# A change to a kernel

A Trainium2 kernel in raw Bass. Each change is traced through the code before it is run; then its result is given, and at the end why.

## The inputs

From the reference program:

~~~python
D_MODEL = 1024
BATCH = 1
SEQ = 512
DEPTH = 2
DEC_BATCH = 8
DEC_SEQ = 1
PAST_LEN = 512
PAGE_SIZE = 128
M_HEADS = 4
M_HEAD_DIM = 128
G_HEADS = 4
G_KEY_DIM = 64
G_VAL_DIM = 128
G_GATE_RANK = 16
G_GATE_TAU = 16.0
A_HEADS = 8
A_QK_DIM = 64
A_V_DIM = 128
CHUNK = 64
Q_BLOCK = 128
FFN_HIDDEN = 2816
CONV_WIDTH = 3
NORM_EPS = 1e-6
N_REC_LAYERS = (DEPTH + 1) // 2
N_ATT_LAYERS = DEPTH // 2
M_W = M_HEADS * M_HEAD_DIM
GK_W = G_HEADS * G_KEY_DIM
GV_W = G_HEADS * G_VAL_DIM
REC_IN_SIZES = (M_W, M_W, M_W, M_W, M_HEADS, M_HEADS, GK_W, GK_W, GV_W, GV_W, G_GATE_RANK)
REC_IN_W = sum(REC_IN_SIZES)
REC_OUT_W = M_W + GV_W
A_QK_W = A_HEADS * 2 * A_QK_DIM
A_V_W = A_HEADS * A_V_DIM
ATT_IN_W = 2 * A_QK_W + A_V_W
kernel_name = 'hybrid_mlstm_gla_diffattn_convffn_step'
~~~

The reference program's inputs, by name, type and shape:

~~~text
x_prompt: float32 [1, 512, 1024]
x_sample: float32 [8, 1, 1024]
state_mlstm_C: float32 [1, 8, 4, 128, 128]
state_mlstm_n: float32 [1, 8, 4, 128]
state_mlstm_m: float32 [1, 8, 4]
state_gla_S: float32 [1, 8, 4, 64, 128]
state_ffn_conv: float32 [2, 8, 2, 2816]
cache_k: float32 [1, 40, 128, 8, 128]
cache_v: float32 [1, 40, 128, 8, 128]
page_table: int32 [8, 4]
norm_mix_g: float32 [2, 1024]
norm_ffn_g: float32 [2, 1024]
rec_w_in: float32 [1, 1024, 3608]
rec_b_mgate: float32 [1, 8]
rec_w_gate_up: float32 [1, 16, 256]
rec_b_gate: float32 [1, 256]
rec_m_norm_g: float32 [1, 128]
rec_g_norm_g: float32 [1, 128]
rec_w_out: float32 [1, 1024, 1024]
att_w_in: float32 [1, 1024, 3072]
att_q_norm_g: float32 [1, 64]
att_k_norm_g: float32 [1, 64]
att_lambda_q1: float32 [1, 64]
att_lambda_k1: float32 [1, 64]
att_lambda_q2: float32 [1, 64]
att_lambda_k2: float32 [1, 64]
att_out_norm_g: float32 [1, 128]
att_w_out: float32 [1, 1024, 1024]
ffn_w_up: float32 [2, 1024, 2816]
ffn_w_gate: float32 [2, 1024, 2816]
ffn_conv_w: float32 [2, 3, 2816]
ffn_conv_b: float32 [2, 2816]
ffn_w_down: float32 [2, 2816, 1024]
~~~

## The kernel

This version passes the check below. Parts that the changes do not touch are left out, as marked.

~~~python
import math
from contextlib import ExitStack
import concourse.bass as bass
import numpy as np
from concourse import mybir
P = 128
D_MODEL, T, B = 1024, 512, 8
NT = T + B
HALF = NT // 2
KT = D_MODEL // P
M_HEADS, G_PAIRS, A_HEADS, A_QK = 4, 2, 8, 64
G_KEY = 64
# ... lines 13 to 19 left out
LC_G = 64
NC_G = T // LC_G
SUB = 16
# ... lines 23 to 31 left out
FIRST_SLABS = [28, 0, 4, 8, 12]
# ... lines 33 to 51 left out
    at, out = 0, {}
# ... lines 53 to 56 left out
class Steps:
    def __init__(self, sem, names):
        self.sem, self.names = sem, names.split()
        self.n = len(self.names)
    def at(self, name, r=0):
        return r * self.n + self.names.index(name) + 1
    def all(self, r):
        return r * self.n
def build(nc, a):
    F32, F32R, I32 = mybir.dt.float32, mybir.dt.float32r, mybir.dt.int32
    ALU, ACT, AX = mybir.AluOpType, mybir.ActivationFunctionType, mybir.AxisListType
    V, S, G, TE = nc.vector, nc.scalar, nc.gpsimd, nc.tensor
    ds = bass.ds
    ctx = ExitStack()
    with ctx:
# ... lines 72 to 79 left out
        def sem(name):
            return ctx.enter_context(nc.semaphore(name))
# ... lines 82 to 86 left out
        one = place("one", [P, 1], at=hold)
# ... lines 88 to 97 left out
        at = [norm_at]
        sq = place("sq", [P, 2, NT], at=at)
        rstd = place("rstd", [P, NT], at=at)
        hn = place("hn", [P, 2, NT], at=at)
        at = [region]
# ... lines 103 to 114 left out
        at = [work]
# ... lines 116 to 122 left out
        at = [work]
# ... lines 124 to 130 left out
        kv = place("kv", [P, B, P], at=at)
# ... lines 132 to 142 left out
        at = [region]
        lx = place("lx", [P, 8, SUB, SUB], at=at)
        dg = place("dg", [P, 4, 512], at=at)
        ke = place("ke", [P, NC_G, 3, 48], at=at)
        g_vt = place("g_vt", [64, 2, NC_G, P], at=at)
        g_s = place("g_s", [P, P], at=at)
        assert at[0] <= region + 16 * NT * 4, at[0] - region - 16 * NT * 4
        at = [work]
        log_a = place("log_a", [P, G_PAIRS, NT], at=at)
        bc = place("bc", [P, T], at=at)
        sub0 = place("sub0", [P, NC_G, 4], at=at)
        a_end = place("a_end", [P, NC_G], at=at)
        a_s = place("a_s", [P, B], at=at)
        g_qs = place("g_qs", [P, T], at=at)
        g_qd = place("g_qd", [P, T], at=at)
        g_kd = place("g_kd", [P, T], at=at)
        g_att = place("g_att", [64, 2, NC_G, LC_G], at=at)
        g_kdt = place("g_kdt", [64, NC_G, P], at=at)
        g_h = place("g_h", [P, 2, NT], at=at)
        assert at[0] <= norm_at, (at[0], norm_at)
        ln_t = g_h
        at = [region]
# ... lines 165 to 167 left out
        at = [region]
# ... lines 169 to 175 left out
        at = [region]
# ... lines 177 to 184 left out
        qs = place("qs", [P, A_HEADS, B], at=at)
        ks = place("ks", [P, A_HEADS, B], at=at)
# ... lines 187 to 210 left out
        qd = place("qd", [P, A_HEADS, P], at=at)
        at = [region]
# ... lines 213 to 217 left out
        ps = ctx.enter_context(nc.psum_tensor("ps", [P, 8, 512], F32))
# ... lines 219 to 221 left out
        def c_(name):
            for table, t in ((CONSTS, cst), (CONSTS_REC, crec), (CONSTS_ATT, catt)):
                cols = columns(table)[0]
                if name in cols:
                    return t[:, cols[name][0]:cols[name][1]]
        def half(bank, h):
            return ps[:, bank + h, 0:HALF]
        def pair(bank):
            return ps[:, bank:bank + 2, 0:HALF]
        def two(ap):
            return ap.rearrange("p (a t) -> p a t", a=2)
        IDENT, ONES = c_("ident"), c_("ones")
# ... lines 234 to 249 left out
        nA = Steps(sem("norm_act"), "sq0 sq1 sq2 sq3 sq4 sq5 sq6 sq7 lr rms hi0 hi1 hi2 hi3 hi4 hi5 hi6 hi7")
        nD = Steps(sem("norm_dve"), "n0 lo0 n1 lo1 n2 lo2 n3 lo3 n4 lo4 n5 lo5 n6 lo6 n7 lo7")
        nP = Steps(sem("norm_pe"), "s0 s1 s2 s3 s4 s5 s6 s7")
        gtD = Steps(sem("gate_dve"), "f i neg lf b m lfm ms ri a nm r20 r21 r22 r23 s0 s1 s2 mo0")
        gtA = Steps(sem("gate_act"), "exp ln acol")
        gtP = Steps(sem("gate_pe"), "acol")
        mP = Steps(sem("mlstm_pe"), "bc0 bc1 bc2 bcs scores vtr ktr num0 st0 num1 st1 num2 st2 num3 st3 kb qb dens ssq")
        mA = Steps(sem("mlstm_act"), "ws wi en e kt vt gate abs abs_s sq lr rms")
        mD = Steps(sem("mlstm_dve"), "em qw ve p cn0 cn1 cn2 cn3 nend den rden h vw kw nw ns nq kv cs cq hs dn rd hs2 t mix")
        hA, hD = Steps(sem("mlstm_out_act"), "hi"), Steps(sem("mlstm_out_dve"), "lo")
        mG = Steps(sem("mlstm_pool"), "dk cw dq")
        lP = Steps(sem("decay_pe"), "up")
        lA = Steps(sem("decay_act"), "exp ln")
# ... lines 263 to 275 stand in the diff
        NEXT = "sqq lrq rq kr sqk vr lrk rk vt ssq ssk vtr qn kn"
        def both(engine, names):
            last = " ".join(n for n in names.split() if n not in NEXT.split())
            return Steps(sem("att_" + engine), names), Steps(sem("last_" + engine), last)
        aP, zP = both("pe", "s0 qb s1 ssq t0 v0 s2 t1 v1 s3 t2 v2 t3 v3 st ssk sso mb vtr pv")
        aA, zA = both("act", "sqq ex0 qb ex1 lrq rq att0 ex2 att1 kr sqk ex3 att2 att3 sqo vr lrk rk lro ro se vt")
        aD, zD = both("dve", "m0 x0 nx0 r0 rc0 e0 a0 m1 x1 nx1 mul0 red0 r1 rc1 e1 a1 m2 x2 nx2 mul1 red1 r2 rc2 e2 a2 "
                      "m3 x3 nx3 mul2 red2 r3 rc3 e3 a3 mul3 red3 smax dmx qn kn msv sub mix oall lall")
        aG = Steps(sem("att_pool"), "qd ks vs")
        bP = Steps(sem("first_pe"), "sqs ssq ssk vtr")
        bA = Steps(sem("first_act"), "sqs lrs rqs sqq lrq rq kr sqk vr lrk rk vt")
        bD = Steps(sem("first_dve"), "qs qn kn")
        lamP = Steps(sem("lam_pe"), "sum")
        lamA = Steps(sem("lam_act"), "exp")
        lamD = Steps(sem("lam_dve"), "prod sub lam c0 c1 go")
        tP = Steps(sem("soft_pe"), "new ssq")
        tA = Steps(sem("soft_act"), "ex sq lr rms hi")
        tD = Steps(sem("soft_dve"), "zero new0 new1 newc mt d1 d2 l1 l2 r o1 v1 o2 o3 c1 a mix lo")
        eA = Steps(sem("heads_act"), "hi0 hi1 hi2")
        eD = Steps(sem("heads_dve"), "lo0 lo1 lo2")
        block = ctx.enter_context(nc.Block())
        def wait(eng, steps, name, r=0):
            eng.wait_ge(steps.sem, steps.at(name, r))
# ... lines 299 to 301 left out
        def _(sp):
# ... lines 303 to 326 left out
            for p in range(G_PAIRS):
                wait(sp, gA, "dgc3", p)
                wait(sp, gG, "za", p)
                for hh in range(2):
                    sp.dma_start(a["blocks"][p, hh].rearrange("(q m) x -> m q x", m=4),
                                 dg[hh::32, :, :]).then_inc(dg_out, 16)
                sp.wait_ge(dg_out, 32 * (p + 1))
                for j in range(4):
                    t = slice(SUB * j, SUB * (j + 1))
                    src = a["blocks"][p].rearrange("h (c j) (u s t) -> j u s h c t", c=NC_G, u=2, t=SUB)[j // 2, j % 2]
                    for hh in range(2):
                        sp.dma_start(g_att[t, hh, :, t], src[:, hh]).then_inc(diag_in, 16)
# ... lines 339 to 372 left out
        def _(pe):
            def multiply(name, hi, lo, i, s, bank, k_at, ks, first, last, ready=None):
                f = FIRST[name]
                buf = (f + s) % 2
# ... lines 377 to 443 left out
            for h in range(M_HEADS):
# ... lines 445 to 458 left out
                for bank, row in ((0, r_intra), (1, r_inter), (6, r_negm)):
                    TE.matmul(ps[:, bank, :], SEL[0:4, h, :], row[:, :], start=True, stop=True).then_inc(mP.sem, 1)
# ... lines 461 to 465 left out
                for bank, rows in ((5, v), (4, k)):
                    if bank == 4:
                        wait(pe, mA, "ws", h)
                    for c in range(NC_M):
                        ins = TE.transpose(ps[:, bank, c * P:(c + 1) * P], rows[:, c * P:(c + 1) * P], IDENT)
# ... lines 471 to 504 left out
                wait(pe, mA, "sq", h)
                wait(pe, mD, "kv", h)
                for n in range(2):
                    ins = TE.matmul(half(4, n), ONES, sq[:, 0, n * HALF:(n + 1) * HALF], start=True, stop=True)
                ins.then_inc(mP.sem, 1)
                part(5)
            pe.wait_ge(mD.sem, mD.all(M_HEADS))
            pe.wait_ge(drained, S_REC_IN)
            for p in range(G_PAIRS):
                for n in range(2):
                    ins = TE.matmul(half(2 * p, n), c_("w_gate_up")[64:80, p * P:(p + 1) * P],
                                    gates[64:80, n * HALF:(n + 1) * HALF], start=True, stop=True)
            ins.then_inc(lP.sem, 1)
# ... lines 518 to 531 stand in the diff
                ins.then_inc(gP.sem, 1)
                wait(pe, gA, "vt", p)
                wait(pe, gA, "kdt", p)
                for c in range(NC_G):
                    wait(pe, gD, f"xq{c}", p)
                    if c in (4, 6):
                        wait(pe, gA, f"dgc{c // 2 - 2}", p)
                    flat = lx[:, 4 * (c % 2):4 * (c % 2) + 4, :, :].rearrange("p b s t -> p (b s t)")
                    for m in range(2):
                        row = 32 * (2 * (c % 2) + m)
                        ins = TE.matmul(ps[row:row + 32, 2 + c // 2 % 2, :], c_("half_sum"), flat[:, 512 * m:512 * m + 512],
                                        start=True, stop=True)
                    ins.then_inc(gP.sem, 1)
                    for hh in range(2):
                        r = slice(64 * hh, 64 * hh + 64)
                        for j in range(1, 4):
                            at_ = c * LC_G + j * SUB
                            ins = TE.matmul(ps[0:SUB * j, 4 + hh, at_:at_ + SUB], ke[r, c, j - 1, 0:SUB * j],
                                            g_qs[r, at_:at_ + SUB], start=True, stop=True)
                    if c == NC_G - 1:
                        ins.then_inc(gP.sem, 1)
                    t = slice(c * LC_G, (c + 1) * LC_G)
                    if c:
# ... lines 555 to 561 stand in the diff
                        ins = TE.matmul(ps[r, c % 2, 0:P], g_kdt[:, c, r], g_vt[:, hh, c, :], start=True, stop=True)
                    ins.then_inc(gP.sem, 1)
                wait(pe, gG, "dv", p)
                wait(pe, gA, "dgc3", p)
                for n in range(2):
                    for hh, half_ones in ((0, c_("ones_lo")), (1, c_("ones_hi"))):
                        ins = TE.matmul(ps[:, 2 + n, :], half_ones,
                                        g_dv[:, hh, 4 * n:4 * n + 4, :].rearrange("p b v -> p (b v)"),
                                        start=hh == 0, stop=hh == 1)
                ins.then_inc(gP.sem, 1)
                wait(pe, gA, "at", p)
# ... lines 573 to 580 stand in the diff
                    r = slice(64 * hh, 64 * hh + 64)
                    for b in range(B):
                        ins = TE.matmul(ps[:, hh, 256 + b:257 + b], g_ss[r, b, :], z[r, 16 + p, T + b:T + b + 1],
                                        start=True, stop=True)
# ... lines 585 to 592 stand in the diff
            pe.wait_ge(gD.sem, gD.all(G_PAIRS))
            project("rec_out", S_OUT)
            norm(1, 0, FIRST["rec_out"] + 5)
            project("ffn0", S_FFN, 1)
            wait(pe, fD, "lo", FT - 1)
# ... lines 598 to 604 left out
            HALVES = c_("ones_half")
            def sums(bank, n, steps):
                for g in range(2):
                    ins = TE.matmul(half(bank, g), HALVES, sq3[:, n, g * HALF:(g + 1) * HALF], start=True, stop=True)
                ins.then_inc(steps.sem, 1)
            def v_rows(steps):
                for c in range(4):
                    ins = TE.transpose(ps[:, 0, c * P:(c + 1) * P], vn[:, c * P:(c + 1) * P], IDENT)
                ins.then_inc(steps.sem, 1)
# ... lines 614 to 625 left out
            def head(h, u, r_=None, first=False, last=False):
# ... lines 627 to 654 left out
                if first:
                    wait(pe, bA, "vt")
# ... lines 657 to 764 left out
        def _(act):
            LN_EXP = "natural_log_exp_and_others"
            def rsqrt(out, total, n, steps, ln, r=0):
                S.activation(out, total, ACT.Ln, bias=eps[:, :], scale=1.0 / n).then_inc(steps.sem, 1)
                wait(act, steps, ln, r)
                return S.activation(out, out, ACT.Exp, scale=-0.5)
# ... lines 771 to 785 left out
                rsqrt(two(rstd[:, :]), pair(bank), D_MODEL, nA, "lr", r).then_inc(nA.sem, 1)
# ... lines 787 to 796 left out
            def rec_step(n):
# ... lines 798 to 803 left out
                bank = 2 * (n % 4) if n < len(FIRST_SLABS) else 2
# ... lines 805 to 836 left out
            S.activation(f_log[:, :], f_neg[:, :], ACT.Exp).then_inc(gtA.sem, 1)
# ... lines 838 to 842 left out
            S.copy(a_col[:, :, :], ps[:, 7, 0:4 * NC_M].rearrange("p (c h) -> p c h", h=4)).then_inc(gtA.sem, 1)
            for h in range(M_HEADS):
                first = len(FIRST_SLABS) + PER_HEAD * h
                wait(act, mP, "bcs", h)
                S.activation(w_s[:, :, :].rearrange("p a b -> p (a b)"), ps[:, 4, 0:3 * B], ACT.Exp).then_inc(mA.sem, 1)
                S.activation(w_int[:, :], ps[:, 1, :], ACT.Exp).then_inc(mA.sem, 1)
                if h:
                    wait(act, mD, "mix", h - 1)
                S.activation(e_negm[:, :], ps[:, 6, :], ACT.Exp).then_inc(mA.sem, 1)
                wait(act, mD, "em", h)
                for c in range(NC_M):
                    ins = S.activation(e_mat[:, c, :], e_mat[:, c, :], ACT.Exp, bias=a_col[:, c, h:h + 1])
                ins.then_inc(mA.sem, 1)
                wait(act, mP, "ktr", h)
                S.copy(k_tok[:, :, :].rearrange("p c k -> p (c k)"), ps[:, 4, :]).then_inc(mA.sem, 1)
                S.copy(v_tok[:, :, :].rearrange("p c k -> p (c k)"), ps[:, 5, :]).then_inc(mA.sem, 1)
# ... lines 859 to 876 left out
                S.activation(sq[:, 0, :], h_head[:, :], ACT.Square).then_inc(mA.sem, 1)
                rec_step(first + 4)
                wait(act, mP, "ssq", h)
                rsqrt(two(rstd[:, :]), pair(4), P, mA, "lr", h).then_inc(mA.sem, 1)
                rec_step(first + 5)
            act.wait_ge(slab_done, S_REC_IN)
            wait(act, mD, "mix", M_HEADS - 1)
            S.copy(h_hi[:, 0:4, :], z[:, 12:16, :]).then_inc(hA.sem, 1)
            wait(act, lD, "neg")
# ... lines 886 to 911 stand in the diff
                    wait(act, gP, f"dg{2 * n + 1}", p)
                    S.copy(dg[:, n, :], ps[:, 2 + n % 2, :]).then_inc(gA.sem, 1)
                exps(0)
                exps(1)
                wait(act, gP, "kdt", p)
                S.copy(g_kdt[:, :, :].rearrange("p (n c) v -> p n (c v)", n=2), ps[0:64, 2:4, :]).then_inc(gA.sem, 1)
                S.activation(a_s[:, :], log_a[:, p, T:NT], ACT.Exp).then_inc(gA.sem, 1)
# ... lines 919 to 928 left out
                wait(act, gP, "off", p)
                wait(act, gG, "za", p)
                for hh in range(2):
                    for j in range(1, 4):
                        r, t = slice(0, SUB * j), slice(SUB * j, SUB * (j + 1))
# ... lines 934 to 953 stand in the diff
            walk(act, "down0", split, nothing)
            norm(2, 6, lambda c: act.wait_ge(drained, FIRST["down0"] + 2 * (c + 1)))
            walk(act, "att_q", split, tile_out("att_q", zq))
            S.preload_act_table_set(LN_EXP)
            wait(act, lamP, "sum")
            S.activation(lam[:, 2:4], ps[:, 0, 0:2], ACT.Exp).then_inc(lamA.sem, 1)
# ... lines 960 to 963 left out
            S.activation(qs_r[:, :, :], zq[:, :, T:NT], ACT.Square).then_inc(bA.sem, 1)
            wait(act, bP, "sqs")
            rsqrt(qs_t[:, :, :].rearrange("p h b -> p (h b)"), ps[:, 6, 0:64], A_QK, bA, "lrs").then_inc(bA.sem, 1)
            S.activation(sq3[:, 0, :], zq[:, 0, :], ACT.Square).then_inc(bA.sem, 1)
            wait(act, bP, "ssq")
            rsqrt(two(rs3[:, 0, :]), pair(2), A_QK, bA, "lrq").then_inc(bA.sem, 1)
            act.wait_ge(slab_done, F_KV + 1)
            S.copy(two(kraw[:, :]), pair(0)).then_inc(bA.sem, 1)
            S.activation(two(sq3[:, 1, :]), pair(0), ACT.Square).then_inc(bA.sem, 1)
            split("att_kv", 0, 2, KT)
            act.wait_ge(slab_done, F_KV + 2)
            S.copy(two(vn[:, :]), pair(0)).then_inc(bA.sem, 1)
            split("att_kv", 0, 3, KT)
            wait(act, bP, "ssk")
            rsqrt(two(rs3[:, 1, :]), pair(4), A_QK, bA, "lrk").then_inc(bA.sem, 1)
            wait(act, bP, "vtr")
            S.copy(v_t2[:, 0, :, :].rearrange("p c v -> p (c v)"), ps[:, 0, :]).then_inc(bA.sem, 1)
            def head(h, u, i, h0, last=False):
                sP_, sA_, sD_, r = (zP, zA, zD, 0) if last else (aP, aA, aD, h)
                def exps(k):
                    wait(act, sD_, f"nx{k}", r)
                    for c in range(2):
                        ins = S.activation(e_att[:, k % 2, c, 0:(k + 1) * P], ps[:, 2 + c, 0:(k + 1) * P], ACT.Exp,
                                           bias=mx[:, k % 2, c:c + 1], scale=A_QK ** -0.5, accum_out=sm[:, k % 2, c:c + 1])
                    ins.then_inc(sA_.sem, 1)
                def copy_t(k):
                    wait(act, sP_, f"t{k}", r)
                    S.copy(at_t[:, k % 2, 0:(k + 1) * P], ps[:, 4, 0:(k + 1) * P]).then_inc(sA_.sem, 1)
                if not last:
                    S.activation(sq3[:, 0, :], zq_of(h + 1), ACT.Square).then_inc(sA_.sem, 1)
                exps(0)
                wait(act, sP_, "qb", r)
                S.copy(qb[:, :].rearrange("p (n k) -> p n k", n=2), ps[:, 6:8, :]).then_inc(sA_.sem, 1)
                exps(1)
                if not last:
                    wait(act, sP_, "ssq", r)
                    rsqrt(two(rs3[:, 0, :]), pair(6), A_QK, sA_, "lrq", r).then_inc(sA_.sem, 1)
# ... lines 1001 to 1003 left out
                if not last:
                    n0 = F_KV + 2 * (h + 1)
                    act.wait_ge(slab_done, n0 + 1)
                    S.copy(two(kraw[:, :]), pair(0)).then_inc(sA_.sem, 1)
                    S.activation(two(sq3[:, 1, :]), pair(0), ACT.Square).then_inc(sA_.sem, 1)
                    split("att_kv", i, 2 * (h0 + 2), KT)
                exps(3)
                if last:
                    S.copy(h_hi[:, 0:4, 0:T], zq[:, 0:4, 0:T]).then_inc(eA.sem, 1)
                copy_t(2)
                copy_t(3)
                if last:
                    S.copy(h_hi[:, 4:7, 0:T], zq[:, 4:7, 0:T]).then_inc(eA.sem, 1)
# ... lines 1017 to 1029 left out
                flat = s_sc[:, :, :].rearrange("p j k -> p (j k)")
# ... lines 1031 to 1047 left out
            rsqrt(s_r2[:, 1, :], ps[:, 6, 0:64], P, tA, "lr").then_inc(tA.sem, 1)
# ... lines 1049 to 1057 left out
        def _(dve):
# ... lines 1059 to 1104 left out
                        dve.wait_ge(fD.sem, fD.at("t0", r))
# ... lines 1106 to 1166 left out
            def rows(ap, n):
                return ap.unsqueeze(2).to_broadcast([P, ap.shape[1], n])
            def cols_(ap, n):
                return ap.unsqueeze(1).to_broadcast([P, n, ap.shape[1]])
            for h in range(M_HEADS):
# ... lines 1172 to 1191 left out
                flat = e_mat[:, :, :].rearrange("p c t -> p (c t)")
# ... lines 1193 to 1196 left out
                for c in range(NC_M):
# ... lines 1198 to 1202 left out
                    else:
                        wait(dve, mD, f"cn{c - 1}", h)
                        V.scalar_tensor_tensor(out=c_n[:, :], in0=c_n[:, :], scalar=w_int[:, (c + 1) * P - 1:(c + 1) * P],
                                               in1=ps[:, c % 2, 0:2 * P], op0=ALU.mult, op1=ALU.add).then_inc(mD.sem, 1)
# ... lines 1207 to 1221 left out
                V.tensor_tensor(n_s[:, h, :], nw[:, :], k_ws[:, :], ALU.add).then_inc(mD.sem, 1)
# ... lines 1223 to 1227 left out
                V.tensor_tensor(kv[:, :, :], row4, rows(v_ws[:, :], P), ALU.mult).then_inc(mD.sem, 1)
                wait(dve, mG, "cw", h)
                wait(dve, mD, "kv", h)
                V.tensor_tensor(c_s[:, :, :], c_s[:, :, :], kv[:, :, :], ALU.add).then_inc(mD.sem, 1)
# ... lines 1232 to 1234 left out
                V.tensor_tensor(kv[:, :, :], c_s[:, :, :], row0, ALU.mult).then_inc(mD.sem, 1)
                wait(dve, mD, "cq", h)
                V.tensor_reduce(hnum_s[:, :], kv[:, :, :], AX.X, ALU.add).then_inc(mD.sem, 1)
# ... lines 1238 to 1245 left out
                V.tensor_tensor(hn[:, 0, :], h_head[:, :], rstd[:, :], ALU.mult).then_inc(mD.sem, 1)
# ... lines 1247 to 1251 left out
            V.tensor_tensor(h_lo[:, 0:4, :], z[:, 12:16, :], h_hi[:, 0:4, :].bitcast(F32), ALU.subtract).then_inc(hD.sem, 1)
# ... lines 1253 to 1256 left out
            for p in range(G_PAIRS):
                ins = V.tensor_scalar(two(log_a[:, p, :]), pair(2 * p), p_("b_gate", p, 1), None, ALU.add)
            ins.then_inc(lD.sem, 1)
            wait(dve, lD, "z")
            V.scalar_tensor_tensor(out=ln_t[:, :, :], in0=log_a[:, :, :], scalar=-1.0, in1=log_a[:, :, :], op0=ALU.mult,
                                   op1=ALU.min).then_inc(lD.sem, 1)
            wait(dve, lA, "ln")
            V.scalar_tensor_tensor(out=log_a[:, :, :], in0=log_a[:, :, :], scalar=0.0, in1=ln_t[:, :, :], op0=ALU.min,
                                   op1=ALU.subtract).then_inc(lD.sem, 1)
            wait(dve, lD, "lf")
            V.tensor_scalar(log_a[:, :, :], log_a[:, :, :], 1.0 / 16.0, None, ALU.mult).then_inc(lD.sem, 1)
            V.tensor_scalar(z[:, 16:18, :], z[:, 16:18, :], float(G_KEY) ** -0.5, None, ALU.mult).then_inc(lD.sem, 1)
# ... lines 1269 to 1307 stand in the diff
                    V.tensor_tensor(buf, buf, block_cols(k, i), ALU.mult).then_inc(gD.sem, 1)
                    wait(dve, gD, f"xk{i}", p)
                    V.tensor_tensor(buf, buf, block_rows(q, i), ALU.mult).then_inc(gD.sem, 1)
                def state(c):
                    wait(dve, gP, f"s{c}", p)
                    if c == 0:
                        if p:
                            dve.wait_ge(gs_out, 16)
                        V.tensor_copy(g_s[:, :], ps[:, 0, 0:P]).then_inc(gD.sem, 1)
                    else:
                        wait(dve, gP, f"o{c}", p)
# ... lines 1319 to 1364 stand in the diff
            walk(dve, "down0", split, down_drain("down0"))
            norm(2, "g_mix1")
            walk(dve, "att_q", split, nothing)
            V.tensor_tensor(lam[0:64, 0:2], p_("lam_q")[0:64, :], p_("lam_k")[0:64, :], ALU.mult).then_inc(lamD.sem, 1)
            wait(dve, lamA, "exp")
            V.tensor_tensor(lam[:, 0:1], lam[:, 2:3], lam[:, 3:4], ALU.subtract).then_inc(lamD.sem, 1)
            wait(dve, lamD, "sub")
            V.tensor_scalar(lam[:, 0:1], lam[:, 0:1], LAM_INIT, None, ALU.add).then_inc(lamD.sem, 1)
# ... lines 1373 to 1380 left out
            V.scalar_tensor_tensor(out=qs[:, :, :], in0=zq[:, :, T:NT], scalar=p_("g_q"), in1=qs_t[:, :, :], op0=ALU.mult,
# ... lines 1382 to 1390 left out
            def head(h, u, i, h0, last=False):
                sP_, sA_, sD_, r = (zP, zA, zD, 0) if last else (aP, aA, aD, h)
                def stats(k):
                    wait(dve, sP_, f"s{k}", r)
                    s = ps[:, 2:4, :]
                    V.tensor_tensor(s[:, :, k * P:(k + 1) * P], s[:, :, k * P:(k + 1) * P], cols_(c_("causal"), 2),
                                    ALU.add).then_inc(sD_.sem, 1)
# ... lines 1398 to 1401 left out
                def combine(k):
# ... lines 1403 to 1413 left out
                    V.scalar_tensor_tensor(out=a_att[:, b, w], in0=e_att[:, b, 0, w], scalar=rs[:, b, 0:1],
                                           in1=e_att[:, b, 1, w], op0=ALU.mult, op1=ALU.subtract).then_inc(sD_.sem, 1)
                def page(j):
# ... lines 1417 to 1423 left out
                    V.tensor_reduce(s_sc[:, j, :], s_prod[:, :].rearrange("p (h d) -> p h d", d=A_QK), AX.X,
                                    ALU.add).then_inc(sD_.sem, 1)
# ... lines 1426 to 1494 left out
            V.tensor_tensor(total, total, w_new, ALU.add).then_inc(tD.sem, 1)
# ... lines 1496 to 1502 left out
            V.tensor_tensor(out, out, new, ALU.add).then_inc(tD.sem, 1)
# ... lines 1504 to 1508 left out
            V.tensor_tensor(s_o[:, :], halves(out, 0), s_o2[:, :], ALU.subtract).then_inc(tD.sem, 1)
# ... lines 1510 to 1513 left out
            V.tensor_tensor(h_lo[:, :, T:NT], s_o2[:, :].rearrange("p (b h) -> p h b", b=B), h_hi[:, :, T:NT].bitcast(F32),
                            ALU.subtract).then_inc(tD.sem, 1)
# ... lines 1516 to 1520 left out
        def _(pool):
            def times_rows(out, a_, row, n):
                return G.tensor_tensor(out, a_, row.unsqueeze(2).to_broadcast([P, B, n]), ALU.mult)
            def spread(out, row, n=B):
                return G.tensor_tensor(out, IDENT.unsqueeze(1).to_broadcast([P, n, P]),
                                       row.unsqueeze(2).to_broadcast([P, n, P]), ALU.mult)
# ... lines 1527 to 1535 left out
            for h in range(M_HEADS):
# ... lines 1537 to 1541 left out
                if h:
                    wait(pool, mD, "hs", h - 1)
# ... lines 1544 to 1550 left out
                pool.dma_start(a["o_c"][:, h], c_n[:, 0:P]).then_inc(c_out, 16)
                wait(pool, mD, "cs", h)
                pool.dma_start(a["o_cs"][:, h], c_s[:, :, :]).then_inc(cs_out, 16)
            pool.dma_start(a["o_n"], n_end[:, :]).then_inc(outs, 16)
            pool.dma_start(a["o_ns"], n_s[:, :, :]).then_inc(outs, 16)
            pool.wait_ge(mD.sem, mD.all(M_HEADS))
# ... lines 1557 to 1563 stand in the diff
                    pool.wait_ge(cs_out, 16 * M_HEADS)
                    G.memset(g_att[:, :, :, :], 0.0).then_inc(gG.sem, 1)
                wait(pool, gP, f"dg{NC_G - 1}", p)
                pool.wait_ge(dg_out, 32 * (p + 1))
                if p:
# ... lines 1569 to 1573 left out
                wait(pool, gA, "as", p)
# ... lines 1575 to 1577 left out
                pool.dma_start(a["o_s"][:, p], g_s[:, :]).then_inc(gs_out, 16)
                wait(pool, gD, "ss", p)
                pool.dma_start(a["o_ss"][:, p], g_ss[:, :, :]).then_inc(gss_out, 16)
            pool.wait_ge(gs_out, 16 * G_PAIRS)
            pool.wait_ge(gss_out, 16 * G_PAIRS)
# ... lines 1583 to 1585 left out
            pool.wait_ge(fD.sem, fD.all(FT))
# ... lines 1587 to 1589 left out
            def head(h, u, first=False):
                if first:
                    wait(pool, bD, "qs")
                else:
                    wait(pool, aP, "qb", h - 1)
                row = qs[:, :, h] if isinstance(h, int) else qs[:, :, ds(h, 1)].rearrange("p h o -> p (h o)")
                spread(qd[:, :, :], row, A_HEADS).then_inc(aG.sem, 1)
# ... lines 1597 to 1601 left out
                G.tensor_copy(ks[:, one_head, :], kn[:, u:u + 1, T:NT]).then_inc(aG.sem, 1)
# ... lines 1603 to 1617 left out
            pool.wait_ge(fD.sem, fD.all(2 * FT))
# ... lines 1619 to 1625 left out
            pool.wait_ge(gs_out, 16 * G_PAIRS)
# ... lines 1627 to 1646 left out
    before = (i[:, None] <= i[None, :])
# ... lines 1648 to 1670 left out
    def column(values, rows=P, at=0):
# ... lines 1672 to 1741 left out
~~~

## The check

Each version is built for the chip and then run in the instruction-level simulator with its race detector on. The run must end, and the outputs must be finite and agree with the reference within bounds. A version can fail by a data race, a semaphore race, a deadlock, NaN or inf, wrong values, a read of memory that it has not written, or a refusal by the build. The simulator fills memory that was never written with NaN and refuses most reads of bytes that still belong to an earlier tile. The race detector takes semaphore waits and drains, with what follows from them, as order. Queue order serves between TensorE's matmuls and transposes, except in the row-tile case below; on another engine it does not order a compute instruction's write after an earlier compute instruction's read, whatever the distance. It also counts as data races, when nothing orders them, two engines on one PSUM bank and 32-partition quadrant, reads included; two matmuls from different row tiles of one tiling mode into one bank and quadrant; and two Pool instructions in which different Q7 cores both read or both write the same 16 partitions, the cores being counted from each operand's start partition. A wait on an engine's compute instruction covers its earlier compute instructions. Most reads of SBUF or PSUM bytes last written under another tensor's name are refused, padding included.

## Change 1, to the kernel above

~~~diff
--- before.py
+++ after.py
@@ -263,13 +263,17 @@
         lD = Steps(sem("decay_dve"), "z neg lf la q8 sub0")
         fA = Steps(sem("ffn_act"), "u tail gelu hi")
         fD = Steps(sem("ffn_dve"), "t0 t1 s1 t2 s0 prod lo")
+        dA = Steps(sem("gla_decay_act"), "eb qe aend ke kend")
+        dD = Steps(sem("gla_decay_dve"), "bc sb qe ke kem kend qs ks qd kd")
+        xD = Steps(sem("gla_diff_dve"), "x0 xm0 x1 xm1")
         gP = Steps(sem("gla_pe"), "vt kdt dg0 s0 " + " ".join(f"dg{c} o{c} s{c}" for c in range(1, NC_G - 1))
                    + " dg7 off o7 s7 vb oi os ssq0 ssq1")
-        gA = Steps(sem("gla_act"), "eb vt qe aend ke kend ex0 ex1 kdt as ex2 dgc0 ex3 ex4 dgc1 ex5 ex6 dgc2 ex7 dgc3 at o0 o1 "
+        gA = Steps(sem("gla_act"), "vt ex0 ex1 kdt as ex2 dgc0 ex3 ex4 dgc1 ex5 ex6 dgc2 ex7 dgc3 at "
                    "sq0 sq1 lr0 rms0 lr1 rms1 hi0 hi1")
-        gD = Steps(sem("gla_dve"), "bc sb qe ke kem kend x0 xm0 x1 xm1 qs ks qd kd " + " ".join(
+        gD = Steps(sem("gla_dve"), " ".join(
             f"xk{i} xq{i} xk{i + 1} xq{i + 1} c{i} " + (f"x{i + 2} xm{i + 2} c{i + 1} x{i + 3} xm{i + 3}" if i + 2 < NC_G
-                                                        else f"c{i + 1}") for i in range(0, NC_G, 2)) + " kv ss h0 h1 hs0 hs1 t0 mix0 lo0 t1 mix1 lo1")
+                                                        else f"c{i + 1}") for i in range(0, NC_G, 2))
+                   + " kv ss tp0 t0 mix0 tp1 t1 mix1 lo0 lo1")
         gG = Steps(sem("gla_pool"), "za dv sa")
         small = Steps(sem("small"), "one eps")
         pads = Steps(sem("pads"), "pad")
@@ -518,14 +522,16 @@
             wait(pe, lD, "z")
             for p in range(G_PAIRS):
                 if p:
-                    pe.wait_ge(gD.sem, gD.all(p))
+                    wait(pe, gD, "t1", p - 1)
                 for hh in range(2):
                     for c in range(NC_G):
                         bank = (6, 0)[hh] + c // 4
                         ins = TE.transpose(ps[0:64, bank, (c % 4) * P:(c % 4 + 1) * P],
                                            z[:, 20 + 2 * p + hh, c * LC_G:(c + 1) * LC_G], IDENT)
                 ins.then_inc(gP.sem, 1)
-                wait(pe, gD, "kd", p)
+                wait(pe, dD, "kd", p)
+                if p:
+                    wait(pe, gA, "rms1", p - 1)
                 for c in range(NC_G):
                     ins = TE.transpose(ps[0:64, 2 + c // 4, (c % 4) * P:(c % 4 + 1) * P],
                                        g_kd[:, c * LC_G:(c + 1) * LC_G], IDENT)
@@ -555,7 +561,7 @@
                         wait(pe, gD, f"c{c - 1}", p)
                         for hh in range(2):
                             r = slice(64 * hh, 64 * hh + 64)
-                            ins = TE.matmul(ps[:, 6 + hh, t], g_s[r, :], g_qd[r, t], start=True, stop=True)
+                            ins = TE.matmul(ps[:, 6 + hh, t], g_s[r, :], g_qd[r, t], start=c == 1, stop=False)
                         ins.then_inc(gP.sem, 1)
                     for hh in range(2):
                         r = slice(64 * hh, 64 * hh + 64)
@@ -573,8 +579,8 @@
                 pe.wait_ge(diag_in, 8 * 16 * (p + 1))
                 for c in range(NC_G):
                     for hh in range(2):
-                        ins = TE.matmul(ps[:, 4 + hh, c * LC_G:(c + 1) * LC_G], g_vt[:, hh, c, :], g_att[:, hh, c, :],
-                                        start=True, stop=True)
+                        ins = TE.matmul(ps[:, 6 + hh, c * LC_G:(c + 1) * LC_G], g_vt[:, hh, c, :], g_att[:, hh, c, :],
+                                        start=False, stop=c == NC_G - 1)
                 ins.then_inc(gP.sem, 1)
                 wait(pe, gD, "ss", p)
                 for hh in range(2):
@@ -585,8 +591,7 @@
                 ins.then_inc(gP.sem, 1)
                 for hh in range(2):
                     wait(pe, gA, f"sq{hh}", p)
-                    wait(pe, gD, f"h{hh}", p)
-                    bank = (4, 6)[hh]
+                    bank = (4, 2)[hh]
                     for n in range(2):
                         ins = TE.matmul(half(bank, n), ONES, sq[:, hh, n * HALF:(n + 1) * HALF], start=True, stop=True)
                     ins.then_inc(gP.sem, 1)
@@ -886,26 +891,27 @@
             S.activation(ln_t[:, :, :], ln_t[:, :, :], ACT.Exp).then_inc(lA.sem, 1)
             wait(act, lA, "exp")
             S.activation(ln_t[:, :, :], ln_t[:, :, :], ACT.Ln, bias=one[:, :]).then_inc(lA.sem, 1)
-            for p in range(G_PAIRS):
-                wait(act, gD, "bc", p)
-                S.activation(g_qd[:, :], bc[:, :], ACT.Exp).then_inc(gA.sem, 1)
+            def decays(p):
+                wait(act, dD, "bc", p)
+                S.activation(g_qd[:, :], bc[:, :], ACT.Exp).then_inc(dA.sem, 1)
+                wait(act, dD, "qe", p)
+                S.activation(g_qs[:, :], g_qs[:, :], ACT.Exp).then_inc(dA.sem, 1)
+                S.activation(a_end[:, :], bc[:, LC_G - 1::LC_G], ACT.Exp).then_inc(dA.sem, 1)
+                wait(act, dD, "kem", p)
+                S.activation(ke[:, :, :, :].rearrange("p c j s -> p (c j s)"),
+                             ke[:, :, :, :].rearrange("p c j s -> p (c j s)"), ACT.Exp).then_inc(dA.sem, 1)
+                wait(act, dD, "kend", p)
+                S.activation(g_kd[:, :], g_kd[:, :], ACT.Exp).then_inc(dA.sem, 1)
+            def chunks(p):
                 wait(act, gP, "vt", p)
                 for hh in range(2):
                     bank = (6, 0)[hh]
                     ins = S.copy(g_vt[:, hh, :, :].rearrange("p (n c) v -> p n (c v)", n=2), ps[0:64, bank:bank + 2, :])
                 ins.then_inc(gA.sem, 1)
-                wait(act, gD, "qe", p)
-                S.activation(g_qs[:, :], g_qs[:, :], ACT.Exp).then_inc(gA.sem, 1)
-                S.activation(a_end[:, :], bc[:, LC_G - 1::LC_G], ACT.Exp).then_inc(gA.sem, 1)
-                wait(act, gD, "kem", p)
-                S.activation(ke[:, :, :, :].rearrange("p c j s -> p (c j s)"),
-                             ke[:, :, :, :].rearrange("p c j s -> p (c j s)"), ACT.Exp).then_inc(gA.sem, 1)
-                wait(act, gD, "kend", p)
-                S.activation(g_kd[:, :], g_kd[:, :], ACT.Exp).then_inc(gA.sem, 1)
                 if p:
                     act.wait_ge(gss_out, 16)
                 def exps(i):
-                    wait(act, gD, f"xm{i}", p)
+                    wait(act, xD if i < 2 else gD, f"xm{i}", p)
                     flat = lx[:, 4 * (i % 2):4 * (i % 2) + 4, :, :].rearrange("p b s t -> p (b s t)")
                     S.activation(flat, flat, ACT.Exp).then_inc(gA.sem, 1)
                 def blocks(n):
@@ -934,20 +940,24 @@
                         ins = S.copy(g_att[r, hh, :, t],
                                      ps[r, 4 + hh, :].rearrange("p (c t) -> p c t", c=NC_G)[:, :, t])
                 ins.then_inc(gA.sem, 1)
+            def outputs(p):
                 for hh in range(2):
-                    wait(act, gP, "o7", p)
-                    S.copy(g_h[:, hh, LC_G:T], ps[:, 6 + hh, LC_G:T]).then_inc(gA.sem, 1)
-                for hh in range(2):
-                    wait(act, gD, f"hs{hh}", p)
-                    S.activation(sq[:, hh, :], g_h[:, hh, :], ACT.Square).then_inc(gA.sem, 1)
+                    wait(act, gP, "oi", p)
+                    S.activation(sq[:, hh, 0:T], ps[:, 6 + hh, :], ACT.Square)
+                    wait(act, gP, "os", p)
+                    S.activation(sq[:, hh, T:NT], ps[:, hh, 256:256 + B], ACT.Square).then_inc(gA.sem, 1)
                 for hh in range(2):
                     wait(act, gP, f"ssq{hh}", p)
-                    if hh:
-                        wait(act, gD, "t0", p)
-                    rsqrt(two(rstd[:, :]), pair((4, 6)[hh]), P, gA, f"lr{hh}", p).then_inc(gA.sem, 1)
+                    rsqrt(two(sq[:, hh, :]), pair((4, 2)[hh]), P, gA, f"lr{hh}", p).then_inc(gA.sem, 1)
                 for hh in range(2):
                     wait(act, gD, f"mix{hh}", p)
                     S.copy(h_hi[:, 4 + 2 * p + hh, :], hn[:, hh, :]).then_inc(gA.sem, 1)
+            decays(0)
+            for p in range(G_PAIRS):
+                chunks(p)
+                if p + 1 < G_PAIRS:
+                    decays(p + 1)
+                outputs(p)
             walk(act, "rec_out", split, nothing)
             norm(1, 0, lambda c: act.wait_ge(drained, FIRST["rec_out"] + c + 1))
             ffn(0)
@@ -1269,39 +1279,50 @@
             V.memset(sub0[:, :, :], 0.0).then_inc(lD.sem, 1)
             wait(dve, lD, "sub0")
             mask = c_("diag_mask")
-            for p in range(G_PAIRS):
-                q, k = z[:, 16 + p, :], z[:, 18 + p, :]
-                q_t = q[:, 0:T].rearrange("p (c t) -> p c t", c=NC_G)
-                k_t = k[:, 0:T].rearrange("p (c t) -> p c t", c=NC_G)
+            def block_rows(ap, i):
+                return ap[:, i * LC_G:(i + 1) * LC_G].rearrange("p (b t) -> p b t", t=SUB).unsqueeze(2)\
+                    .to_broadcast([P, 4, SUB, SUB])
+            def block_cols(ap, i):
+                return ap[:, i * LC_G:(i + 1) * LC_G].rearrange("p (b t) -> p b t", t=SUB).unsqueeze(3)\
+                    .to_broadcast([P, 4, SUB, SUB])
+            def differences(i, p):
+                steps = xD if i < 2 else gD
+                if i >= 2:
+                    wait(dve, gP, f"dg{i - 2}", p)
+                buf = lx[:, 4 * (i % 2):4 * (i % 2) + 4, :, :]
+                V.tensor_tensor(buf, block_rows(bc, i), block_cols(bc, i), ALU.subtract).then_inc(steps.sem, 1)
+                wait(dve, steps, f"x{i}", p)
+                flat = buf.rearrange("p b s t -> p b (s t)")
+                V.tensor_tensor(flat, flat, cols_(mask, 4), ALU.add).then_inc(steps.sem, 1)
+            def decays(p):
                 bc_c = bc[:, :].rearrange("p (c t) -> p c t", c=NC_G)
-                def block_rows(ap, i):
-                    return ap[:, i * LC_G:(i + 1) * LC_G].rearrange("p (b t) -> p b t", t=SUB).unsqueeze(2)\
-                        .to_broadcast([P, 4, SUB, SUB])
-                def block_cols(ap, i):
-                    return ap[:, i * LC_G:(i + 1) * LC_G].rearrange("p (b t) -> p b t", t=SUB).unsqueeze(3)\
-                        .to_broadcast([P, 4, SUB, SUB])
-                V.tensor_tensor_scan(bc[:, :], c_("reset_g"), log_a[:, p, 0:T], 0.0, ALU.mult, ALU.add).then_inc(gD.sem, 1)
-                wait(dve, gD, "bc", p)
+                V.tensor_tensor_scan(bc[:, :], c_("reset_g"), log_a[:, p, 0:T], 0.0, ALU.mult, ALU.add).then_inc(dD.sem, 1)
+                wait(dve, dD, "bc", p)
                 V.tensor_copy(sub0[:, :, 1:4], bc[:, :].rearrange("p (c j t) -> p c j t", c=NC_G, j=4)[:, :, 0:3, SUB - 1])\
-                    .then_inc(gD.sem, 1)
-                wait(dve, gD, "sb", p)
+                    .then_inc(dD.sem, 1)
+                wait(dve, dD, "sb", p)
                 V.tensor_tensor(g_qs[:, :].rearrange("p (j t) -> p j t", t=SUB),
                                 bc[:, :].rearrange("p (j t) -> p j t", t=SUB),
-                                rows(sub0[:, :, :].rearrange("p c j -> p (c j)"), SUB), ALU.subtract).then_inc(gD.sem, 1)
+                                rows(sub0[:, :, :].rearrange("p c j -> p (c j)"), SUB), ALU.subtract).then_inc(dD.sem, 1)
                 V.tensor_tensor(ke[:, :, :, :], sub0[:, :, 1:4].unsqueeze(3).to_broadcast([P, NC_G, 3, 48]),
-                                bc_c[:, :, 0:48].unsqueeze(2).to_broadcast([P, NC_G, 3, 48]), ALU.subtract).then_inc(gD.sem, 1)
-                wait(dve, gD, "ke", p)
-                V.tensor_scalar(ke[:, :, :, :], ke[:, :, :, :], 0.0, None, ALU.min).then_inc(gD.sem, 1)
+                                bc_c[:, :, 0:48].unsqueeze(2).to_broadcast([P, NC_G, 3, 48]), ALU.subtract).then_inc(dD.sem, 1)
+                wait(dve, dD, "ke", p)
+                V.tensor_scalar(ke[:, :, :, :], ke[:, :, :, :], 0.0, None, ALU.min).then_inc(dD.sem, 1)
                 V.tensor_tensor(g_kd[:, :].rearrange("p (c t) -> p c t", c=NC_G),
-                                bc_c[:, :, LC_G - 1:LC_G].to_broadcast([P, NC_G, LC_G]), bc_c, ALU.subtract).then_inc(gD.sem, 1)
-                def differences(i):
-                    if i >= 2:
-                        wait(dve, gP, f"dg{i - 2}", p)
-                    buf = lx[:, 4 * (i % 2):4 * (i % 2) + 4, :, :]
-                    V.tensor_tensor(buf, block_rows(bc, i), block_cols(bc, i), ALU.subtract).then_inc(gD.sem, 1)
-                    wait(dve, gD, f"x{i}", p)
-                    flat = buf.rearrange("p b s t -> p b (s t)")
-                    V.tensor_tensor(flat, flat, cols_(mask, 4), ALU.add).then_inc(gD.sem, 1)
+                                bc_c[:, :, LC_G - 1:LC_G].to_broadcast([P, NC_G, LC_G]), bc_c, ALU.subtract).then_inc(dD.sem, 1)
+            def factors(p):
+                q, k = z[:, 16 + p, :], z[:, 18 + p, :]
+                k_t = k[:, 0:T].rearrange("p (c t) -> p c t", c=NC_G)
+                wait(dve, dA, "qe", p)
+                V.tensor_tensor(g_qs[:, :], g_qs[:, :], q[:, 0:T], ALU.mult).then_inc(dD.sem, 1)
+                wait(dve, dA, "ke", p)
+                V.tensor_tensor(ke[:, :, :, :], ke[:, :, :, :],
+                                k_t[:, :, 0:48].unsqueeze(2).to_broadcast([P, NC_G, 3, 48]), ALU.mult).then_inc(dD.sem, 1)
+                V.tensor_tensor(g_qd[:, :], g_qd[:, :], q[:, 0:T], ALU.mult).then_inc(dD.sem, 1)
+                wait(dve, dA, "kend", p)
+                V.tensor_tensor(g_kd[:, :], g_kd[:, :], k[:, 0:T], ALU.mult).then_inc(dD.sem, 1)
+            def chunks(p):
+                q, k = z[:, 16 + p, :], z[:, 18 + p, :]
                 def products(i):
                     buf = lx[:, 4 * (i % 2):4 * (i % 2) + 4, :, :]
                     wait(dve, gA, f"ex{i}", p)
@@ -1319,46 +1340,45 @@
                         wait(dve, gD, f"c{c - 1}", p)
                         V.scalar_tensor_tensor(out=g_s[:, :], in0=g_s[:, :], scalar=a_end[:, c:c + 1],
                                                in1=ps[:, c % 2, 0:P], op0=ALU.mult, op1=ALU.add).then_inc(gD.sem, 1)
-                differences(0)
-                differences(1)
-                wait(dve, gA, "qe", p)
-                V.tensor_tensor(g_qs[:, :], g_qs[:, :], q[:, 0:T], ALU.mult).then_inc(gD.sem, 1)
-                wait(dve, gA, "ke", p)
-                V.tensor_tensor(ke[:, :, :, :], ke[:, :, :, :],
-                                k_t[:, :, 0:48].unsqueeze(2).to_broadcast([P, NC_G, 3, 48]), ALU.mult).then_inc(gD.sem, 1)
-                V.tensor_tensor(g_qd[:, :], g_qd[:, :], q[:, 0:T], ALU.mult).then_inc(gD.sem, 1)
-                wait(dve, gA, "kend", p)
-                V.tensor_tensor(g_kd[:, :], g_kd[:, :], k[:, 0:T], ALU.mult).then_inc(gD.sem, 1)
                 for i in range(0, NC_G, 2):
                     products(i)
                     products(i + 1)
                     for n in (i, i + 1):
                         state(n)
                         if n + 2 < NC_G:
-                            differences(n + 2)
+                            differences(n + 2, p)
+            def outputs(p):
+                q, k = z[:, 16 + p, :], z[:, 18 + p, :]
                 wait(dve, gP, "vb", p)
                 V.tensor_tensor(g_kv[:, :, :], ps[:, 2:4, :].rearrange("p n (b k) -> p (n b) k", k=P), rows(k[:, T:NT], P),
                                 ALU.mult).then_inc(gD.sem, 1)
                 wait(dve, gG, "sa", p)
                 wait(dve, gD, "kv", p)
                 V.tensor_tensor(g_ss[:, :, :], g_ss[:, :, :], g_kv[:, :, :], ALU.add).then_inc(gD.sem, 1)
-                wait(dve, gP, "oi", p)
-                for hh in range(2):
-                    wait(dve, gA, f"o{hh}", p)
-                    V.tensor_tensor(g_h[:, hh, LC_G:T], g_h[:, hh, LC_G:T], ps[:, 4 + hh, LC_G:T], ALU.add)
-                    V.tensor_copy(g_h[:, hh, 0:LC_G], ps[:, 4 + hh, 0:LC_G]).then_inc(gD.sem, 1)
-                for hh in range(2):
-                    wait(dve, gP, "os", p)
-                    V.tensor_copy(g_h[:, hh, T:NT], ps[:, hh, 256:256 + B]).then_inc(gD.sem, 1)
+                if p + 1 < G_PAIRS:
+                    differences(0, p + 1)
+                    differences(1, p + 1)
                 for hh in range(2):
                     wait(dve, gA, f"rms{hh}", p)
-                    V.tensor_tensor(g_h[:, hh, :], g_h[:, hh, :], rstd[:, :], ALU.mult).then_inc(gD.sem, 1)
+                    V.tensor_tensor(g_h[:, hh, 0:T], ps[:, 6 + hh, :], sq[:, hh, 0:T], ALU.mult).then_inc(gD.sem, 1)
+                    V.tensor_tensor(g_h[:, hh, T:NT], ps[:, hh, 256:256 + B], sq[:, hh, T:NT], ALU.mult).then_inc(gD.sem, 1)
                     wait(dve, gD, f"t{hh}", p)
                     V.scalar_tensor_tensor(out=hn[:, hh, :], in0=g_h[:, hh, :], scalar=p_("g_g"), in1=z[:, 24 + 2 * p + hh, :],
                                            op0=ALU.mult, op1=ALU.mult).then_inc(gD.sem, 1)
+                for hh in range(2):
                     wait(dve, gA, f"hi{hh}", p)
                     c = 4 + 2 * p + hh
                     V.tensor_tensor(h_lo[:, c, :], hn[:, hh, :], h_hi[:, c, :].bitcast(F32), ALU.subtract).then_inc(gD.sem, 1)
+            decays(0)
+            differences(0, 0)
+            differences(1, 0)
+            factors(0)
+            for p in range(G_PAIRS):
+                chunks(p)
+                if p + 1 < G_PAIRS:
+                    decays(p + 1)
+                    factors(p + 1)
+                outputs(p)
             walk(dve, "rec_out", split, out_drain("rec_out"))
             norm(1, "g_ffn0")
             ffn(0)
@@ -1557,7 +1577,7 @@
             pool.wait_ge(drained, S_REC_IN)
             for p in range(G_PAIRS):
                 if p:
-                    pool.wait_ge(gD.sem, gD.all(p))
+                    wait(pool, gP, "oi", p - 1)
                     G.memset(g_att[:, :, :, :], 0.0).then_inc(gG.sem, 1)
                 else:
                     pool.wait_ge(c_out, 16 * M_HEADS)
~~~

### Trace

1. Hunks in order.
- Step names: new semaphores dA, dD and xD; gA and gD lose the decay names, and gD gains `tp0 t0 mix0 tp1 t1 mix1 lo0 lo1`.
- PE loop head: waits gD `t1` and, before kdt, dD `kd` and gA `rms1`.
- PE o matmuls (banks 6+hh): `start=c == 1, stop=False`.
- PE oi matmuls move from banks 4+hh to 6+hh with `start=False`.
- PE ssq1 moves to banks 2 and 3, and the waits on h0/h1 go.
- ACT is split into decays, chunks and outputs. It squares straight from PSUM, and rsqrt writes into sq.
- DVE is split the same way. Decays and factors of pair 1 precede outputs of pair 0, and `differences(0/1, p+1)` follow `ss`.
- Pool: the g_att memset waits for gP `oi`.

2. Counts per pair. DVE decays increment bc, sb, qe, ke, kem and kend, which is 6. Factors increment qs, ks, qd and kd, which makes 10, and dD has ten names in that order. dA increments eb, qe, aend, ke, kend: 5 of 5. xD gets x0, xm0, x1, xm1: 4 of 4. The gD tail is kv, ss; per hh the g_h 0:T product is tp, the g_h T:NT product is t, then mix; both lo come last. The gA tail is sq0, sq1, lr0, rms0, lr1, rms1, hi0, hi1, as issued. In `exps(i)`, `xD if i < 2 else gD` matches `differences`. No printed line waits for a removed name.

3. Written bits in banks 6 and 7. The vt transposes write banks 6 and 7 (hh=0), so their bits can be set. At c=1, `start=True` writes columns 64:128 over all 128 partitions. The Trainium skill's PSUM page gives the zero region as the whole 2 KiB bank on the written quadrants, so all 512 columns clear. c=2 writes 128:192 on clear bits and overwrites, and so does c=7 at 448:512. oi at c=0 finds columns 0:64 clear and overwrites stale vt data; at c=1..7 it adds. No other PE write enters banks 6 or 7 between: s uses 0/1, dg and vb use 2/3, off uses 4/5. The value is inter plus intra, and for chunk 0 intra alone, as the old code formed it. This closes on values.

4. Row tiles in those banks. o with hh=1 uses `g_s[64:128]`, row tile 64, into bank 7. oi with hh=1 uses 64 partitions of g_vt from 0, row tile 0, into bank 7. Is o7 ordered before oi? `wait(pe, gA, "at", p)` reaches back to gP `off`, which is incremented before o7. The printed wait for dv reaches dg7, and diag_in goes through dgc3 and za. None of these printed waits covers o7. Between the two on PE stand s7 (64 rows, 64 columns) and the four vb matmuls with `half_ones`, which pair with the 128-partition g_dv and so use the whole array. A full-array instruction lies in no separate row tile: queue order puts o7 before vb and vb before oi. The stated exception is two row tiles of one tiling mode, and here a change of mode stands between. Closed by vb, unless the detector compares the pair without following that chain. This remains the main doubt.

5. Bank 1: s7 from row tile 0, then os hh=1 from row tile 64. PE waits gD `ss`, and `ss` comes after DVE waited for `vb`, which covers s7. Bank 5: off (tile 64) is covered by `at`. ssq0 there is full-array and comes after `at`.

6. PSUM reads. The squares of banks 6 and 7 wait for oi; those of columns 256:264 of banks 0/1 wait for os. The second square increments sq and covers the first. While ACT squares banks 6/7, PE writes only banks 0/1. DVE kv on banks 2/3 is covered by `ss` before ssq1 writes them. DVE tp0 reads bank 6 after rms0, while ACT may read banks 2/3 for rsqrt1: disjoint. Both squares precede lr0, so ACT has left banks 6, 7, 0 and 1. The next vt writes 6, 7, 0 and 1 after `t1`, which follows every DVE read there and rms1. kdt of pair 1 writes 2/3 after rms1. Off of pair 1 writes 4/5 after the same t1. Each DVE product has one PSUM input, which is legal.

7. sq. ACT writes squares, PE sums them, and `wait(act, gP, f"ssq{hh}")` comes before rsqrt overwrites that half. rsqrt waits for its own Ln. DVE reads after rms. For pair 1 the overwrite comes after ACT waited `mix1`, which covers the DVE reads. The dtype in `place` is not shown; the allocation carries no dtype argument in the printed line.

8. Pair 1's decays against pair 0's readers. DVE reaches `decays(1)` after `state(7)`, which waited gP s7 and o7. That covers PE's reads of g_qs, ke and g_kd. bc readers: x7 was waited for by its own xm7, and ACT's eb and aend by `wait(dve, dA, "kend", p)`. sub0's readers qe and ke are covered by the same factors waits. On ACT, g_qd is overwritten after dD `bc` of pair 1, issued after the waits on o7 and s7. a_end was last read by c7, an earlier DVE instruction than that bc, so the wait covers it.

9. lx. `differences(0, 1)` writes it after DVE waited vb, past dg7, so PE has read both buffers. Where g_dv, g_kv and g_ss lie is left out. The waits for dg7 and dg_out before dv suggest overlap with lx and dg. If g_dv lies over lx, its reader vb has been waited for. If g_ss lay over lx, the passing code would also write it before gss_out on DVE; ACT waits gss_out before writing dg. g_kv over lx would leave the read by `ss` unwaited, but no printed line places it there.

10. g_att. The memset for pair 1 waits gP `oi` of pair 0. PE had waited diag_in and at, so DMA and ACT writes are finished too. SP and ACT wait for `za` before refilling. g_vt is rewritten after gP `vt` of pair 1, later on PE than oi. g_dv and g_ss of pair 1 come after dg7 and dg_out of pair 1 on Pool; the `if p` lines are left out.

11. g_h and hn. tp0 of pair 1 follows many DVE waits on gD, which cover the mix and lo reads of pair 0. ACT's hi reads are covered by `wait(dve, gA, f"hi{hh}", p)`. Each mix waits for t, which covers tp.

12. Deadlock. After chunks(0), DVE decays and factors need only dA. ACT reaches decays(1) after `at`, which needs off and za. PE waits ss, which needs vb and sa; Pool's sa needs `as`, issued early. ACT outputs need oi, os, ssq and mix. DVE outputs need rms and hi. PE's pair 1 needs t1, and factors(1) are already done. ACT chunks(1) follow outputs(0), and DVE does not need them before. No cycle appears. `gD.all(G_PAIRS)` ends at lo1, after all readers before rec_out.

13. Weighing: values, counts and waits close. The riskiest new access is oi into bank 7 after o7 from another row tile, closed by the full-array vb matmuls between them in queue order. Next comes the unseen placement of g_kv. The forecast is a pass, with a data race as the alternative.

Verdict before the run: it passes the check (chance of passing: 71 in 100).

### Result

The version failed with a data race.

~~~text
PsumBankConflict: PSUM bank conflict (core 0): PE WRITE(ps) and the earlier PE WRITE(ps) both use PSUM bank 7, partitions 0-31, and nothing orders them: the earlier instruction is PE instruction #1696 and engine PE is only synchronized with PE instructions through #1694. PSUM collision: two Tensor Engine matmuls from different row tiles (stationary operands at SBUF partitions 64 and 0, tiling mode 64x128) write the same PSUM bank quadrant (partitions 0-127 and 0-127) without ordering. The PE array runs different row tiles of one tiling mode concurrently; on trn2 this is NRT error 1004 (PSUM_COLLISION) at 4 or more fp32 columns per matmul and silently wrong sums at 1-2 columns.
Prior Instruction I-2982 :  PE Matmult out=[dt.float32@ps_set+4032:[[4096, 128], [1, 64]]] in=[dt.float32@g_qd_108_set+33216:[[512, 64], [1, 64]], dt.float32@g_s_101_set+8192:[[128, 64], [1, 128]]] start_tensor_calc=False stop_tensor_calc=False tile_size=(64, 128) tile_position=(64, 0)  update:S[gla_pe]++1
Current Instruction I-2994 :  PE Matmult out=[dt.float32@ps_set+3584:[[4096, 128], [1, 64]]] in=[dt.float32@g_att_110_set+512:[[1024, 64], [1, 64]], dt.float32@g_vt_100_set+1024:[[2048, 64], [1, 128]]] start_tensor_calc=False stop_tensor_calc=False tile_size=(64, 128) tile_position=(0, 0) 
~~~

## Trying a fix

Step 4 found this pair and closed it wrongly: I-2982 is o7 (`g_s`, partitions 64), I-2994 is the first hh=1 oi (`g_vt`, partitions 0), both bank 7, mode 64x128. The full-array vb supplies no order; PE, synchronized only through #1694, must wait for o7, #1696.

~~~diff
--- before.py
+++ after.py
@@ -578,4 +578,5 @@
                 wait(pe, gA, "at", p)
                 pe.wait_ge(diag_in, 8 * 16 * (p + 1))
+                wait(pe, gP, "o7", p)
                 for c in range(NC_G):
                     for hh in range(2):
~~~

The o7 increment sits on the hh=1 matmul itself, so the wait covers both o7 matmuls and all earlier ones before any oi. No count changes, and the awaited increment is already issued, so no deadlock arises. In bank 1, `ss` orders s7 before os; `t1` orders pair 0 before pair 1. The remaining risk is a hidden race at `differences(0, p + 1)` if the unprinted `g_kv` lies over `lx`. Chance of passing: 84 in 100.

The patched version passed the check.

The run confirms that a wait on `o7` before the `oi` matmuls removes the reported conflict and that no second fault stood behind it; the patched version was not run on a chip. The wait supplies the order that the check found missing and keeps the whole change; whether a chip needed it is doubtful, as the next section says. It gives up only the freedom to start `oi` before o7 completes. The forecast's worry over `g_kv` and `lx` rested on left-out lines, and no race was reported there. The try says that PE "must wait for o7", but a wait on `s7` or `vb`, which PE issues later, would cover o7 as well.

## Why change 1 failed

The rule that decides is in the check's text: queue order serves between TensorE's matmuls and transposes, "except in the row-tile case below", so two writes from different row tiles of one tiling mode to one bank and quadrant need a wait or a drain between them. Before the change, `oi` wrote banks 4 and 5, whose writer from the upper row tile was `off`, and the `at` wait covered it.

The Trainium skill's PSUM page gives error 1004 for overlapping row tiles of one mode at 4 or more columns; these have 64. Whether they could overlap here is not run: four full-array matmuls of 512 columns stand between them, and its TensorE page says that matmuls start and complete in program order. Harm is therefore unclear, and doubtful.

The trace in hindsight. Step 4 found the exact pair, and found that "None of these printed waits covers o7". It then chained queue order through an instruction between, which the check nowhere grants. It also took a change of tiling mode in between as order, though the rule asks only about the two writers. Comparing `g_s[r, :]` at 64 with `g_vt[:, hh, c, :]` at 0, then finding no wait past `off`, gave the answer before the run.

Step 13 called the access "closed by the full-array vb matmuls", although step 4 had kept the doubt open. It ranked the unseen placement of g_kv next; the patched version leaves that placement untouched and passes. Step 6 has a smaller slip, "While ACT squares banks 6/7, PE writes only banks 0/1": once sq0 is incremented, PE may write ssq0 to banks 4 and 5 while ACT squares bank 7. Those banks differ, so nothing follows from it. The written-bit account in step 3 and the counts in step 2 hold.

To carry over. When a change lets two matmuls of one tiling mode write one PSUM bank and quadrant, accumulating or not, compare the row tiles of their stationary operands. Where they differ, look for a drain between them, or a wait on the earlier matmul or on a PE compute instruction after it, and do not count matmuls queued between them as order for this checker.
